# Transformer layer with conditioned modulation, two gated feed-forward blocks and attention

A Trainium2 kernel in Tile, and a series of changes to it. Each change is traced through the code, then its result is given.

The kernel runs one layer: a modulated gated feed-forward block, attention with two kinds of heads, and a second feed-forward block, with layer norms and gates computed from the condition `c`. Large products use seven block products in place of eight, and each fp32 operand is split into a high and a low part that `mm3` multiplies in three passes into PSUM. The modulation columns `modc` come from `ada_mul`, which multiplies rows of `adaT` with the activated condition; most of these blocks are queued in `rest` and paced into `gate_up` by `more_ada`. All SBUF tiles come from tagged rings with a fixed number of slots and all PSUM tiles from eight banks. Tile derives the waits from the tile accesses, and a tile waits for a slot of its tag until an earlier holder's last access is over.

## The inputs

The reference program's inputs, by name, type and shape:

~~~text
x: float32 [1, 1024, 1024]
c: float32 [1, 1024]
w_ada: float32 [1, 1024, 9216]
b_ada: float32 [1, 9216]
ffn1_w_gate: float32 [1, 1024, 2816]
ffn1_w_up: float32 [1, 1024, 2816]
ffn1_w_down: float32 [1, 2816, 1024]
w_in: float32 [1, 1024, 2312]
b_forget: float32 [1, 8]
swa_sinks: float32 [1, 8]
grp_gain: float32 [1, 1024]
w_out: float32 [1, 1024, 1024]
ffn2_w_gate: float32 [1, 1024, 2816]
ffn2_w_up: float32 [1, 1024, 2816]
ffn2_w_down: float32 [1, 2816, 1024]
ln1_g: float32 [1, 1024]
ln1_b: float32 [1, 1024]
ln2_g: float32 [1, 1024]
ln2_b: float32 [1, 1024]
ln3_g: float32 [1, 1024]
ln3_b: float32 [1, 1024]
~~~

## The kernel

This version passes the check below. Parts that the changes do not touch are left out, as marked.

~~~python
import math
import concourse.bass as bass
import concourse.tile as tile
from concourse import mybir
from concourse._compat import with_exitstack
F32 = mybir.dt.float32
F32R = mybir.dt.float32r
AF = mybir.ActivationFunctionType
ALU = mybir.AluOpType
PSUM = bass.MemoryType.PSUM
DRAM = bass.MemoryType.DRAM
P = 128
D = 1024
S = 1024
HT = 512
KD = D // P
NT = S // P
DFF = 2816
NF = DFF // P
NG = NF // 2
HD = 64
NH = 8
ALPHA = 2.0 ** 0.25
LN_EPS = 1e-5
RMS_EPS = 1e-6
BIG = 1e30
QS = 1.0 / math.sqrt(HD)
NV1 = 5 * HD
NV2 = 5 * HD + NH
TAIL = 2
LOOK = 1
SECOND = 3
EARLY = 3
RATIO = 1.25
RATIO2 = 0.3
KEEP = 8
RING = dict(h=(14, 8192), z=(4, 4096), q=(4, 4096), w=(6, 4096), u=(6, 2048), t=(7, 2048), b=(2, 4096))
BANK = dict(mm=3, o=1, y=2, tp=2)
@with_exitstack
def layer_kernel(ctx, tc, xT, x, c, adaT, adab, wg1, wu1, wd1, wqk, wv1, wv2, bf, sinks,
                 gain, wout, wg2, wu2, wd2, lnrow, lncol, consts, albias, out):
    nc = tc.nc
    V, A, G, T, DMA = nc.vector, nc.scalar, nc.gpsimd, nc.tensor, nc.sync
    sb = ctx.enter_context(tc.tile_pool(name="sb", bufs=1))
    ps = ctx.enter_context(tc.tile_pool(name="ps", bufs=1, space=PSUM))
    dr = ctx.enter_context(tc.tile_pool(name="dr", bufs=1, space=DRAM))
    uid = [0]
    def mk(pool, shape, dt, tag, bufs):
        uid[0] += 1
        return pool.tile(shape, dt, tag=tag, name=f"{tag}_{uid[0]}", bufs=bufs)
    def st(tag, shape, dt=F32):
        assert 4 * math.prod(shape[1:]) <= RING[tag][1], (tag, shape)
        return mk(sb, shape, dt, tag, RING[tag][0])
    def const(shape, name, dt=F32):
        return sb.tile(shape, dt, tag=name, name=name, bufs=1)
    def small(shape, tag, bufs=2):
        return mk(sb, shape, F32, "s_" + tag, bufs)
    def psum(tag):
        return mk(ps, [P, HT], F32, tag, BANK[tag])
    def dram(shape, name, dt=F32):
        return dr.tile(shape, dt, tag=name, name=name, bufs=1)
# ... lines 62 to 65 left out
    nhalf = const([P, 8], "nhalf")
    bcol = const([P, 72], "bcol")
    modc = const([P, 72], "modc")
    lnc = const([P, 6, KD], "lnc")
    gaincol = const([P, KD], "gaincol")
    bfb = const([P, NH], "bfb")
    sinkb = const([P, NH], "sinkb")
    nsink = const([P, NH], "nsink")
    def mod(m):
        return modc[:, m * KD:(m + 1) * KD]
    def mod_b(m):
        return bcol[:, m * KD:(m + 1) * KD]
    def split(hi, lo, src):
        A.copy(hi, src)
        V.tensor_tensor(lo, src, hi.bitcast(F32), ALU.subtract)
    def mm3(o, lh, ll, rh, rl, start, stop, more=False):
        T.matmul(o, lh, rh, start=start, stop=False, skip_group_check=more)
        T.matmul(o, lh, rl, start=False, stop=False, skip_group_check=more)
        T.matmul(o, ll, rh, start=False, stop=stop, skip_group_check=more)
    def halves(t):
        return [t[:, :HT], t[:, HT:]]
    def htiles():
        return [st("h", [P, 4, HT], F32R) for _ in range(2)]
    silu = st("b", [P, D])
    def ada_mul(w, j):
        m = j // KD
        s = 0.125 if m in (2, 8) else 0.5
        V.tensor_tensor_reduce(w, w, silu, scale=s, scalar=bcol[:, j:j + 1], op0=ALU.mult,
                               op1=ALU.add, accum_out=modc[:, j:j + 1])
    def ada_block(m, d):
        j = m * KD + d
        w = st("q", [P, D])
        DMA.dma_start(w, adaT[j * P:(j + 1) * P, :])
        ada_mul(w, j)
    gate_row = dram([3, KD, P], "gate_row")
    def gate_store(i, m):
        pt = psum("tp")
        T.transpose(pt[:KD, :P], mod(m), ident)
        r = small([32, P], "row", 1)[:KD]
        A.copy(r, pt[:KD, :P])
        DMA.dma_start(gate_row[i], r)
    def gate_load(i):
        g = st("b", [P, D])
        DMA.dma_start(g, gate_row[i].rearrange("a b -> (a b)").partition_broadcast(P))
        return g
    def rows2(i, scale=None, ring="h"):
        rr = [st("b", [P, D]) for _ in range(2)] if ring == "b" else [st("h", [P, 2, D])]
        rr = rr if ring == "b" else [rr[0][:, q] for q in range(2)]
        for q in range(2):
            DMA.dma_start(rr[q], lnrow[i + q].partition_broadcast(P))
            if scale is not None:
                A.mul(rr[q], rr[q], scale)
        return rr
    begun_stats = {}
    def ln_early(k, src):
        begun_stats[k] = small([P, 2, 6], "bn2", 4)
        V.bn_stats(begun_stats[k][:, 1], src[:, HT:])
# ... lines 123 to 135 left out
    def ln_norm(src, k=None):
        mv, rs = ln_stats(src, k)
        V.tensor_scalar(src, src, mv[:, 0:1], rs, op0=ALU.subtract, op1=ALU.mult)
    def fold_mod(i, msh, msc, name):
        scc = const([P, KD], name + "_sc")
        shc = const([P, KD], name + "_sh")
        V.tensor_tensor(scc, lnc[:, 2 * i], mod(msc), ALU.mult)
        V.tensor_tensor(shc, lnc[:, 2 * i + 1], mod(msc), ALU.mult)
        V.tensor_tensor(shc, shc, mod(msh), ALU.add)
        return scc, shc
    def ht_chunk(zn, m, d, dst):
        pt = psum("tp")
        for k in range(4):
            T.transpose(pt[:, k * P:(k + 1) * P], zn[k][:, d * P:(d + 1) * P], ident)
        A.activation(dst, pt, AF.Identity, bias=m[1][:, d:d + 1], scale=m[0][:, d:d + 1])
    ANAMES = ("A11", "S1", "A12", "A22", "S2", "S3", "S4")
    aT = [dram([7, NG, P, HT], f"aT{i}") for i in range(2)]
    def a_store(ai, g, a):
        def store(n, src, eng=DMA):
            i = ANAMES.index(n)
            eng.dma_start(aT[ai][i:i + 2, g].rearrange("q p c -> p q c"), src.rearrange("p (q c) -> p q c", q=2))
        (a11, a21), (a12, a22) = halves(a[0]), halves(a[1])
        s = st("b", [P, S])
        s4 = st("t", [P, HT])
        s2, s3 = halves(s)
        V.tensor_tensor(s3, a11, a21, ALU.subtract)
        V.tensor_tensor(a21, a21, a22, ALU.add)
# ... lines 163 to 167 left out
        DMA.dma_start(aT[ai][6, g], s4)
    def t_sum(n, hd, ops, d, eng):
        b11, b12 = halves(hd[d])
        b21, b22 = halves(hd[d + 4])
        if n == "T1":
            t = b11
            eng.tensor_tensor(t, b12, b11, ALU.subtract)
        elif n == "T2":
            t = st("t", [P, HT])
            eng.tensor_tensor(t, b22, b11, ALU.subtract)
        elif n == "T3":
            t = b12
            eng.tensor_tensor(t, b22, b12, ALU.subtract)
        else:
            t = b21
            eng.tensor_tensor(t, b21, ops["sT2", d], ALU.subtract)
        ops["s" + n, d] = t
    def t_split(n, ops, d):
        if n not in ops:
            ops[n] = htiles()
        split(ops[n][0][:, d], ops[n][1][:, d], ops["s" + n, d])
    ORDER = (1, 6, 2, 5, 7, 3, 4)
    ORDER0 = (6, 5, 3, 7, 4)
    def w_ops(w, c, order=ORDER):
        r = {}
        for i in range(2 if 6 in order else 1):
            for k in range(2):
                t = st("u", [P, 4 * P])
                DMA.dma_start(t, w[c + i, :, 4 * k:4 * k + 4, :].rearrange("p a b -> p (a b)"))
                r[i, k] = t
        res = {}
        def put(name, src):
            o = st("w", [P, 2, 4 * P], F32R)
            split(o[:, 0], o[:, 1], src)
            res[name] = o
        src = {1: r[0, 0], 2: r[0, 1], 3: r[0, 1], 4: r.get((1, 1)), 7: r.get((1, 0))}
        for i in order:
            if i in (5, 6) and 5 not in src:
                s1, s2 = st("t", [P, 4 * P]), st("t", [P, 4 * P])
                V.tensor_tensor(s1, r[1, 0], r[1, 1], ALU.add)
                V.tensor_tensor(s2, s1, r[0, 0], ALU.subtract)
                src[5], src[6] = s1, s2
            if i == 7:
                V.tensor_tensor(r[1, 0], r[0, 0], r[1, 0], ALU.subtract)
            if i == 3:
                V.tensor_tensor(r[0, 1], r[0, 1], s2, ALU.subtract)
            put(i, src[i])
        return res
    BOP = {1: "B11", 2: "B21", 3: "B22", 4: "T4", 5: "T1", 6: "T2", 7: "T3"}
    BANKS = "y mm y o mm y mm".split()
    def product(i, wo, ops, bank):
        p = psum(bank)
        w, (bh, bl) = wo[i], ops[BOP[i]]
        for d in range(4):
            ds = slice(d * P, (d + 1) * P)
            mm3(p, w[:, 0, ds], w[:, 1, ds], bh[:, d], bl[:, d], d == 0, d == 3)
        return p
    beside = []
    class Seven:
        def __init__(self, ops, use):
            self.ops, self.use, self.n, self.wo = ops, use, 0, {}
        def run(self, order, hold=None):
            for i in order:
                p = product(i, self.wo, self.ops, BANKS[self.n])
                self.n += 1
                mark = None
                if i == 1:
                    self.p1, self.c11 = halves(st("b", [P, S])) if hold == "b" else [st("t", [P, HT])] * 2
                    if hold == "t":
                        self.c11 = st("t", [P, HT])
                    A.copy(self.p1, p)
                elif i == 2:
                    mark = V.tensor_tensor(self.c11, p, self.p1, ALU.add)
                    if not hold:
                        self.use(0, 0, self.c11)
                elif i == 6:
                    self.u2 = st("t", [P, HT])
                    mark = V.tensor_tensor(self.u2, p, self.p1, ALU.add)
                elif i == 5:
                    self.u4 = st("t", [P, HT])
                    mark = V.tensor_tensor(self.u4, p, self.u2, ALU.add)
                elif i == 7:
                    t = st("t", [P, HT])
                    V.tensor_tensor(t, p, self.u4, ALU.add)
                    mark = V.tensor_tensor(self.u2, p, self.u2, ALU.add)
                    self.use(1, 1, t)
                elif i == 3:
                    t = self.u4 if self.c11 is self.p1 else st("t", [P, HT])
                    mark = V.tensor_tensor(t, p, self.u4, ALU.add)
                    self.use(0, 1, t)
                else:
                    mark = V.tensor_tensor(self.u2, p, self.u2, ALU.add)
                    self.use(1, 0, self.u2)
                if beside and mark is not None:
                    beside[0](mark.ins)
    def gu_pair(ops):
        a = []
        def use_gate(j, hf, t):
            if not a:
                a.extend(st("z", [P, S]) for _ in range(2))
            s = halves(a[j])[hf]
            A.activation(s, t, AF.Tanh, scale=0.5)
            V.scalar_tensor_tensor(s, s, 1.0, t, op0=ALU.add, op1=ALU.mult)
        def use_up(j, hf, t):
            s = halves(a[j])[hf]
            V.tensor_tensor(s, s, t, ALU.mult)
        return a, Seven(ops, use_gate), Seven(ops, use_up)
    def gate_up(wg, wu, ops, ai, g0, wo, a=None, begun=()):
        ahead = list(begun)
        def order_of(s):
            return ORDER0 if s.n else ORDER
        def go(s):
            if s.n:
                s.use(0, 0, s.c11)
            s.run(order_of(s))
        for g in range(g0, NG):
            prev = a
            a, sg, su = ahead.pop(0) if ahead else gu_pair(ops)
            sg.wo.update(wo)
            su.wo.update(w_ops(wu, 2 * g, order_of(su)))
            go(sg)
            if prev:
                a_store(ai, g - 1, prev)
            wo = w_ops(wg, 2 * g + 2, order_of(ahead[0][1]) if ahead else ORDER) if g + 1 < NG else None
            go(su)
        a_store(ai, NG - 1, a)
    DOWN = (("A11", "B11"), ("A12", "B21"), ("S2", "T2"), ("S1", "T1"), ("S4", "B22"), ("S3", "T3"), ("A22", "T4"))
    PBANKS = {0: "tp tp y y", 1: "mm mm mm o", 5: "mm mm mm o"}
    AHEAD = 6
    def down(ai, wd, gate, alpha, load, steps_a, tail=TAIL, early=None):
        cols = [slice(0, HT), slice(HT, D)]
        raw = {}
        mixed = {}
        def home(kind, g):
# ... lines 302 to 314 left out
        def weight(kind, g):
            if kind in ("B11", "B21"):
                return home(kind, g)
            b11, b21, b22, b12 = (raw.get((k, 0, g)) for k in ("B11", "B21", "B22", "B12"))
            if kind == "T2":
                V.tensor_tensor(b11, b12, b11, ALU.subtract)
                t = st("t", [P, HT])
                V.tensor_tensor(t, b22, b11, ALU.subtract)
                V.tensor_tensor(b21, b21, t, ALU.subtract)
                return t
            if kind == "T1":
                V.tensor_tensor(b12, b22, b12, ALU.subtract)
            return {"T1": b11, "B22": b22, "T3": b12, "T4": b21}[kind]
        def operands(an, bn, g, ring):
            if ring == "h":
                t = st("h", [P, 2, 2, HT], F32R)
                a, w = t[:, 0], t[:, 1]
            else:
                a, w = (st(q, [P, 2, HT], F32R) for q in (ring[0], ring[-1]))
            r = st("u", [P, HT])
            DMA.dma_start(r, aT[ai][ANAMES.index(an), g])
            split(a[:, 0], a[:, 1], r)
            split(w[:, 0], w[:, 1], weight(bn, g))
            return a, w
        def stash():
            return st("h", [P, 4, HT])
        def add_to(xt, k, n, s, src=None):
            y = xt[k][:, cols[n]]
            V.tensor_tensor(s, s if src is None else src, gate[:, cols[n]], ALU.mult)
            V.scalar_tensor_tensor(y, y, alpha, s, op0=ALU.mult, op1=ALU.add)
        def ring(i, g):
            if i < 4:
                return "zw"
            return "h" if (g >= NG - tail if i == 6 else i > 4 and g % 2 == 0) else "w"
        plan = [(i, g) for i in range(7) for g in range(NG)]
        made = []
        def get(i, g):
            while len(made) < min(i * NG + g + 1 + (LOOK if i < 5 else 3), len(plan)):
                j, h = plan[len(made)]
                if len(made) >= AHEAD and coming:
                    home(*coming.pop(0))
                made.append(operands(*DOWN[j], h, ring(j, h)))
            return made[i * NG + g]
        todo = []
        xs = []
        sets = {}
        def pop():
            if todo:
                for f in todo.pop(0):
                    f()
        for i in range(7):
            if i in PBANKS:
                sets[i in (1, 5)] = [psum(q) for q in PBANKS[i].split()]
            banks = sets[i in (1, 5, 6)]
            more = i not in PBANKS
            def mul(a, w, g, k):
                mm3(banks[k], a[:, 0, k * P:(k + 1) * P], a[:, 1, k * P:(k + 1) * P], w[:, 0], w[:, 1],
                    g == 0 and not more, g == NG - 1, more)
            tl = tail if i == 6 else 1
            for g in range(NG - tl):
# ... lines 375 to 377 left out
                if i in (0, 4) and 2 <= g < 6:
                    if g == 2:
                        xs.append([])
                    xs[-1].append(load(i // 4, g - 2))
                pop()
            aw = [get(i, g) for g in range(NG - tl, NG)]
# ... lines 384 to 391 left out
            for k in range(4):
# ... lines 393 to 403 left out
                elif i == 6:
                    for _ in range(3):
                        pop()
                    s = xs[1][k][:, cols[0]]
                    V.tensor_tensor(b, b, gate[:, cols[0]], ALU.mult)
                    V.tensor_tensor(s, s, b, ALU.add)
            if i == 1:
                todo = [[lambda k=k: add_to(xs[0], k, 0, c[:, k])] for k in range(4)]
            elif i == 4:
                todo = [[lambda k=k, b=banks[k]: add_to(xs[0], k, 1, c[:, k], b)] for k in range(4)] + steps_a(xs[0])
            elif i == 5:
                def second(k):
                    V.tensor_tensor(u4[:, k], u4[:, k], p7[:, k], ALU.add)
                    add_to(xs[1], k, 1, u4[:, k])
                    if early:
                        early(k, xs[1][k])
                z = [[lambda k=k: second(k)] for k in range(4)]
                z += [[lambda k=k: add_to(xs[1], k, 0, u[:, k])] for k in range(4)]
                for j in range(8):
                    if j < len(todo):
                        todo[j] = z[j] + todo[j]
                    else:
                        todo.append(z[j])
        while todo:
            pop()
        return xs[1]
    for n in range(2):
        cs = slice(n * HT, (n + 1) * HT)
        DMA.dma_start(silu[:, cs], c[0, cs].partition_broadcast(P))
        th = st("t", [P, HT])
        A.activation(th, silu[:, cs], AF.Tanh, scale=0.5)
        V.scalar_tensor_tensor(silu[:, cs], th, 1.0, silu[:, cs], op0=ALU.add, op1=ALU.mult)
    DMA.dma_start(bcol, adab)
    for m in (1, 4, 7, 2, 5, 8):
        V.tensor_scalar(mod_b(m), mod_b(m), 1.0, 0.25 if m in (2, 8) else 1.0, op0=ALU.add, op1=ALU.mult)
    def weight_std(w, c, tag):
        res = []
        full = None if tag == "t" else [st(tag, [P, KD, P], F32R) for _ in range(2)]
        def load(k):
            r = st("u", [P, 4, P])
            DMA.dma_start(r, w[c, :, 4 * k:4 * k + 4, :])
            if full:
                hi, lo = (f[:, 4 * k:4 * k + 4] for f in full)
            else:
                hi, lo = (st(tag, [P, 4, P], F32R) for _ in range(2))
            split(hi, lo, r)
            res.extend((hi[:, d], lo[:, d]) for d in range(4))
        return res, load
    def weight_all(w, c, tag):
        res, load = weight_std(w, c, tag)
        load(0)
        load(1)
        return res
    def start_ffn1():
        ops = {}
        hd = []
        blk = {}
        w0 = w1 = None
        p0 = [[psum("mm"), psum("mm")], [psum("mm"), psum("o")]]
        p1 = [[psum("y"), psum("y")], [psum("tp"), psum("tp")]]
        ada = {}
        def fetch(d):
            if d < KD:
                ada[d] = st("h", [P, 2, D])
                for m in range(2):
                    j = m * KD + d
                    DMA.dma_start(ada[d][:, m], adaT[j * P:(j + 1) * P, :])
                hd.append(st("z" if d < 4 else "q", [P, S]))
                DMA.dma_start(hd[d], xT[d * P:(d + 1) * P, :])
        def modulation(d):
            if d < KD:
                for m in range(2):
                    ada_mul(ada[d][:, m], m * KD + d)
        fetch(0)
        modulation(0)
        for d in range(KD):
            t = hd[d]
            if d:
                fetch(d + 1)
            if d in (0, SECOND):
                if d == 0:
                    w0 = [weight_std(wg1, 0, "w"), weight_std(wu1, 0, "w")]
                for _, load in w0:
                    load(d > 0)
            if d == 0:
                fetch(1)
            A.activation(t, t, AF.Identity, bias=modc[:, d:d + 1], scale=modc[:, KD + d:KD + d + 1])
            if d % 4 == 0:
                for hf in range(2):
                    blk[d // 4, hf] = htiles()
            for hf in range(2):
                hi, lo = blk[d // 4, hf]
                split(hi[:, d % 4], lo[:, d % 4], halves(t)[hf])
            if d in (0, SECOND):
                if d == 0:
                    w1 = [weight_std(wg1, 1, "w"), weight_std(wu1, 1, "t")]
                for _, load in w1:
                    load(d > 0)
            modulation(d + 1)
            for w, p in ((w0, p0), (w1, p1)):
                for q in range(2):
                    for hf in range(2):
                        hi, lo = blk[d // 4, hf]
                        mm3(p[q][hf], *w[q][0][d], hi[:, d % 4], lo[:, d % 4], d == 0, d == KD - 1)
            if d >= 4:
                for n in ("T1", "T2", "T3", "T4"):
                    t_sum(n, hd, ops, d - 4, V)
                for n in ("T1", "T2"):
                    t_split(n, ops, d - 4)
        ops["B11"], ops["B21"], ops["B22"] = blk[0, 0], blk[1, 0], blk[1, 1]
        a = []
        for j, p in enumerate((p0, p1)):
            a.append(st("z", [P, S]))
            for hf in range(2):
                t = halves(a[j])[hf]
                A.activation(t, p[0][hf], AF.Tanh, scale=0.5)
                V.scalar_tensor_tensor(t, t, 1.0, p[0][hf], op0=ALU.add, op1=ALU.mult)
                V.tensor_tensor(t, t, p[1][hf], ALU.mult)
        wo = w_ops(wg1, 2)
        for n in ("T3", "T4"):
            for d in range(4):
                t_split(n, ops, d)
        return ops, wo, a
    ops1, wo1, a1 = start_ffn1()
    DMA.dma_start(ident, consts[0])
    DMA.dma_start(upper, consts[1])
    DMA.dma_start(cmask, consts[2])
    DMA.dma_start(lnc, lncol)
    DMA.dma_start(gaincol, gain)
    DMA.dma_start(bfb, bf[0].partition_broadcast(P))
    DMA.dma_start(sinkb, sinks[0].partition_broadcast(P))
    V.memset(ones, 1.0)
    V.memset(nhalf, -0.5)
    V.tensor_scalar(nsink, sinkb, -1.0, None, op0=ALU.mult)
    rest = [(m, d) for m in range(2, 9) for d in range(KD)]
    rows_due = []
    pace = [0, 0]
    def more_ada(after, every):
        pace[0] += every
        if pace[0] < 120:
            return
        pace[0] -= 120
        while rows_due:
            gate_store(*rows_due.pop(0))
        if rest:
            m, d = rest.pop(0)
            with tc.issue_after(after):
                ada_block(m, d)
            if d == KD - 1 and m in (2, 5, 8):
                rows_due.append(((2, 5, 8).index(m), m))
    def last_rows():
        while rows_due:
            gate_store(*rows_due.pop(0))
    beside.append(lambda ins: more_ada(ins, 57))
    gate_up(wg1, wu1, ops1, 0, 1, wo1, a1)
    beside.clear()
    last_rows()
    xpark = [dram([S, D], f"xpark{i}") for i in range(2)]
    def tok(t):
        return slice(t * P, (t + 1) * P)
    def load_x1(hf, k):
        zt = st("qz"[hf], [P, D])
        DMA.dma_start(zt, x[tok(hf * 4 + k), :])
        return zt
    def affine(zt, rows):
        V.tensor_tensor(zt, zt, rows[0], ALU.mult)
        V.tensor_tensor(zt, zt, rows[1], ALU.add)
    def park_zn(zt, hf, k, rows, park):
        affine(zt[k], rows)
        DMA.dma_start(park[tok(hf * 4 + k), :], zt[k])
    def ln_steps(zt, hf, m, dst, split_to, park=None):
        def norm(k):
            ln_norm(zt[k], k if hf else None)
            if park is not None:
                DMA.dma_start(park[tok(hf * 4 + k), :], zt[k])
        def chunk(d):
            t = dst(d)
            ht_chunk(zt, m, d, t)
            split_to(d, t)
        return [lambda k=k: norm(k) for k in range(4)] + [lambda d=d: chunk(d) for d in range(KD)]
    def run_all(steps):
        for s in steps:
            s()
    h2 = {0: [], 1: []}
    def h2_split(hf):
        def f(d, t):
            if d % 4 == 0:
                h2[hf].append(htiles())
            hi, lo = h2[hf][d // 4]
            if d % 2:
                A.copy(hi[:, d % 4], t)
            else:
                V.tensor_copy(hi[:, d % 4], t)
            V.tensor_tensor(lo[:, d % 4], t, hi[:, d % 4].bitcast(F32), ALU.subtract)
        return f
    def h2c(hf, d):
        hi, lo = h2[hf][d // 4]
        return hi[:, d % 4], lo[:, d % 4]
    def t_tile(d):
        return st("t", [P, HT])
    mod2 = fold_mod(0, 3, 4, "m2")
    xa = []
    def steps1(z):
        xa.extend(z)
        s = ln_steps(z, 0, mod2, t_tile, h2_split(0))
        return [[f] for f in s[:4]] + [[]] * 3 + [[f] for f in s[4:]]
    xb = down(0, wd1, gate_load(0), ALPHA, load_x1,
              steps1, early=ln_early)
    vd = dram([10, P, NT, P], "vd")
    fz = const([P, NT, NH], "fz")
    def wv_load(src, ncol):
        r = []
        def load(d0, nk):
            w = st("h", [P, 2, nk, ncol], F32R)
            for k in range(nk):
                s = st("u", [P, ncol])
                DMA.dma_start(s, src[:, d0 + k, :])
                A.copy(w[:, 0, k], s)
                V.tensor_tensor(w[:, 1, k], s, w[:, 0, k].bitcast(F32), ALU.subtract)
                r.append((w[:, 0, k], w[:, 1, k]))
        return r, [lambda a=a: load(*a) for a in ((0, 3), (3, 3), (6, 2))]
    wva, load_a = wv_load(wv1, NV1)
    wvb, load_b = wv_load(wv2, NV2)
# ... lines 627 to 631 left out
    for hf in range(2):
        for pz, (w, ncol) in enumerate(((wva, NV1), (wvb, NV2))):
            for k in range(4):
                t = hf * 4 + k
                p = psum("y" if hf + pz == 0 and k < 2 else "mm")
                for d in range(KD):
                    hi, lo = h2c(hf, d)
                    mm3(p[:, :ncol], hi[:, k * P:(k + 1) * P], lo[:, k * P:(k + 1) * P],
                        w[d][0], w[d][1], d == 0, d == KD - 1)
                vs = st("w", [P, 5, P], F32R)
# ... lines 642 to 652 left out
    def flat(t):
        return t.rearrange("p a b -> p (a b)")
# ... lines 655 to 707 left out
    def q_stack(ci, e, tag):
        s = st(tag, [P, S], F32R)
        for q in range(2):
            DMA.dma_start(s[q * HD:(q + 1) * HD].bitcast(F32), qkd[ci][q, e * HD:(e + 1) * HD, :])
        return s
    def k_stack(ci, e, tag):
        r = []
        for q in range(2):
            s = st(tag, [P, S], F32R)
            for i in range(2):
                DMA.dma_start(s[i * HD:(i + 1) * HD].bitcast(F32), qkd[ci][q, e * HD:(e + 1) * HD, :])
            r.append(s)
        return r
    def v_load(h0):
        v = st("h", [P, 2, NT, P], F32R)
        for e in range(2):
            DMA.dma_start(v[:, e].bitcast(F32), vd[h0 + e])
        return v
    rd_d = [dram([n, NT, P], f"rd{i}") for i, n in enumerate((4, 4, 2, 2, 2, 2))]
    ond = [dram([P, S], f"ond{i}") for i in range(8)]
    def recip_rows(den, n, dst):
        V.reciprocal(den, den)
        pt = psum("tp")
        T.transpose(pt[:n, :P], den, ident)
        r = small([32, P], "row", 1)[:n]
        A.copy(r, pt[:n, :P])
        DMA.dma_start(dst.rearrange("a b c -> (a b) c"), r)
    def normalise(on, src, ssq, rt):
        for e in range(2):
            DMA.dma_start(rt[e * HD:(e + 1) * HD, :],
                          src[e].rearrange("a b -> (a b)").partition_broadcast(HD))
        V.tensor_tensor(on, on, rt, ALU.mult)
        A.activation(rt, on, AF.Square)
        V.tensor_tensor(ssq, ssq, rt, ALU.add)
    def grp_rstd(ssq, name):
        r = const([P, NT], name)
        pt = psum("tp")
        for t in range(NT):
            T.matmul(pt[:, t:t + 1], ssq[:, tok(t)], ones[:, :1], start=True, stop=True)
        V.tensor_scalar(r, pt[:, :NT], 1.0 / 512, RMS_EPS, op0=ALU.mult, op1=ALU.add)
        G.tensor_tensor(r, r, nhalf[:, :NT], ALU.pow)
        return r
    def half_rows(e):
        return slice(e * HD, (e + 1) * HD), slice((1 - e) * HD, (2 - e) * HD)
# ... lines 752 to 754 left out
    credit = [0.0]
    def load_o(pair, src=None):
        o = st("h", [P, 2, S], F32R)
        if src is None:
            for n in range(2):
                r = st("u", [P, HT])
                DMA.dma_start(r, ond[pair][:, n * HT:(n + 1) * HT])
                split(o[:, 0, n * HT:(n + 1) * HT], o[:, 1, n * HT:(n + 1) * HT], r)
        else:
            split(o[:, 0], o[:, 1], src)
        return o
    def out_w(k, n):
        cs = slice(n * HT, (n + 1) * HT)
        r = st("u", [P, HT])
        DMA.dma_start(r, wout[k * P:(k + 1) * P, cs])
        V.scalar_tensor_tensor(r, r, gaincol[:, k:k + 1], late_c["g"][:, cs], op0=ALU.mult, op1=ALU.mult)
        w = st("w", [P, 2, HT], F32R)
        split(w[:, 0], w[:, 1], r)
        return w
    z2 = []
    def out_unit(os, ws, rst, t, zs):
        p = psum("y")
        for j in range(4):
            mm3(p, os[j][:, 0, tok(t)], os[j][:, 1, tok(t)], ws[j][:, 0], ws[j][:, 1], j == 0, j == 3)
        V.scalar_tensor_tensor(zs, p, rst[:, t:t + 1], zs, op0=ALU.mult, op1=ALU.add)
    def fill(cost):
        credit[0] += cost * RATIO
        while filler and credit[0] >= filler[0][0]:
            c, f = filler.pop(0)
            credit[0] -= c * (1.0 if c > 3 else RATIO / RATIO2)
            f()
    def due(n):
        while projected[0] < n:
            filler.pop(0)[1]()
    projected = [0]
    def add_proj():
        parts = []
        def run(k):
            if not k:
                parts.extend(proj())
            parts[k]()
            projected[0] += k
        filler.extend([(5.1, lambda: run(0)), (5.1, lambda: run(1))])
    def out_init():
        late_c["r"] = grp_rstd(ssq_a, "rA")
        late_c["g"] = gate_load(1)
    def add_out(n):
        ws = []
        def run(t):
            if not t:
                ws.extend(out_w(k, n) for k in range(4))
            if n and t >= NT - KEEP:
                out_unit(oa, ws, late_c["r"], t, z2[t][:, HT:])
                return
            zs = st("u", [P, HT])
            DMA.dma_start(zs, xpark[0][tok(t), n * HT:(n + 1) * HT])
            out_unit(oa, ws, late_c["r"], t, zs)
            DMA.dma_start(zpark[tok(t), n * HT:(n + 1) * HT], zs)
        filler.extend((2.6, lambda t=t: run(t)) for t in range(NT))
    swa = {}
    def swa_init(g):
        r = "zq"[g]
        ks = k_stack(4, g, r)
        qs = [q_stack(2 * g + hh // 2, hh % 2, ("zzqq", "zzzz")[g][hh]) for hh in range(4)]
        ab = st("b", [P, 4, 256])
        DMA.dma_start(ab, albias[4 * g:4 * g + 4].rearrange("h p k -> p h k"))
        swa[g] = dict(ks=ks, qs=qs, ab=ab, mneg=small([P, 4, NT], "mneg"), den=small([P, 4, NT], "den4"))
# ... lines 822 to 874 left out
    def swa_finish(g):
# ... lines 876 to 881 left out
        recip_rows(flat(den), 4 * NT, rd_d[g])
        def rest():
            rt = st("h", [P, 2, S])
            for pp in range(2):
                normalise(on[:, pp], rd_d[g][2 * pp:2 * pp + 2], ssq_a, rt[:, pp])
                DMA.dma_start(ond[2 * g + pp], on[:, pp])
        later.append(rest)
    fox = {}
    def fox_init(pr, e):
        ring = "zq"[e]
        if e == 0:
            fox[pr] = dict(den=small([P, 2, NT], "den2"))
        d = fox[pr]
        d["ks", e] = k_stack(9 + pr, e, ring)
        cb = d["cb", e] = st(ring, [P, S])
        DMA.dma_start(cb, cum_d[2 * pr + e].rearrange("a b -> (a b)").partition_broadcast(P))
        d["qs", e] = q_stack(5 + pr, e, ring)
    def fox_scores(pr, e, q0):
        def strip(i):
# ... lines 901 to 912 left out
            L = (i + 1) * P
# ... lines 914 to 954 left out
            def muls():
                T.matmul(po[:, c0:], vt, ph[:, c0:], start=j == 0, stop=False)
                T.matmul(po[:, c0:], vt, pl[:, c0:], start=False, stop=j == q0 + 3)
# ... lines 958 to 968 left out
    def fox_finish(pr):
        d = fox[pr]
        on, rt = d["on"][:, 0], d["on"][:, 1]
        recip_rows(flat(d["den"]), 2 * NT, rd_d[2 + pr])
        def rest():
            normalise(on, rd_d[2 + pr], ssq_b, rt)
            if pr < 3:
                DMA.dma_start(ond[4 + pr], on)
        later.append(rest)
    def mix(a, b):
        na, nb = len(a), len(b)
        r = sorted([((k + 0.5) / na, 0, f) for k, f in enumerate(a)] + [((k + 0.5) / nb, 1, f) for k, f in enumerate(b)],
                   key=lambda x: x[:2])
        for x in r:
            x[2]()
# ... lines 984 to 1009 left out
    kept = filler[len(filler) - KEEP:]
    del filler[len(filler) - KEEP:]
    credit[0] = 0.0
    units = [(pr, e, q0) for pr in range(4) for e in range(2) for q0 in (4, 0)]
# ... lines 1014 to 1018 left out
    for k, u in enumerate(units):
        nxt = []
        if k and k + 2 < len(units) and units[k + 2][2]:
            if not units[k + 2][1]:
                due(7 + 2 * units[k + 2][0])
            fox_init(*units[k + 2][:2])
        if k + 1 < len(units):
            nxt = fox_scores(*units[k + 1])
        if later:
# ... lines 1028 to 1035 left out
    for t in range(0, NT, 2):
        zz = st("h", [P, 2, D])
        for k in (t, t + 1):
            if k < NT - KEEP:
                DMA.dma_start(zz[:, k - t], zpark[tok(k), :])
            else:
                DMA.dma_start(zz[:, k - t, :HT], zpark[tok(k), :HT])
                DMA.dma_start(zz[:, k - t, HT:], xpark[0][tok(k), HT:])
            z2.append(zz[:, k - t])
    for c, f in kept:
        f()
    rB = grp_rstd(ssq_b, "rB")
    ob = [load_o(4 + pr) for pr in range(3)] + [load_o(7, on_last)]
    mod3 = fold_mod(1, 6, 7, "m3")
    hd = []
    ops2 = {}
    def h3_dst(hf):
        def f(d):
            if hf == 0:
                hd.append(st("z" if d < 4 else "q", [P, S]))
            return halves(hd[d])[hf]
        return f
    def h3_split(hf):
        def f(d, t):
            n = "B%d%d" % (d // 4 + 1, hf + 1)
            if n[2] == "2":
                return
            if d % 4 == 0:
                ops2[n] = htiles()
            split(ops2[n][0][:, d % 4], ops2[n][1][:, d % 4], t)
        return f
# ... lines 1067 to 1075 left out
    early = []
    begun = [gu_pair(ops2), gu_pair(ops2)]
    for s, w, g, ring in ((begun[0][1], wg2, 0, "b"), (begun[0][2], wu2, 0, "b"), (begun[1][1], wg2, 1, "t"))[:EARLY]:
        s.wo.update(w_ops(w, 2 * g, (1, 2)))
        early.append(lambda s=s, ring=ring: s.run((1, 2), ring))
    wo2 = w_ops(wg2, 0, ORDER0)
    steps = ln_steps(z2[4:], 1, mod3, h3_dst(1), h3_split(1), xpark[1])
    run_all(steps[:8])
    run_all(steps[8:])
    run_all(early)
    for d in range(4):
        for n in ("T1", "T2"):
            t_sum(n, hd, ops2, d, V)
        t_split("T2", ops2, d)
    for d in range(4):
        t_split("T1", ops2, d)
        t_sum("T4", hd, ops2, d, V)
    ops2["B22"] = htiles()
    for d in range(4):
        split(ops2["B22"][0][:, d], ops2["B22"][1][:, d], halves(hd[d + 4])[1])
        t_sum("T3", hd, ops2, d, V)
    for n in ("T3", "T4"):
        for d in range(4):
            t_split(n, ops2, d)
    beside.append(lambda ins: more_ada(ins, 10))
    gate_up(wg2, wu2, ops2, 1, 0, wo2, begun=begun)
    beside.clear()
    assert not rest
    last_rows()
    r2 = []
    def load_x2(hf, k):
        if not r2:
            r2.extend(rows2(2, ALPHA))
        zs = st("qz"[hf], [P, D])
        DMA.dma_start(zs, xpark[1][tok(hf * 4 + k), :])
        affine(zs, r2)
        return zs
    r3 = []
    def final_a(zt):
        sc = {}
        def stats(k):
            if not r3:
                r3.extend(rows2(4))
            nb, rs = small([P, 1], "nb", 4), small([P, 1], "rs", 4)
            s1, s2, nm, ve = (q[:, j:j + 1] for q in [small([P, 2, 6], "bn", 2)[:, 0]] for j in range(4))
            A.activation(zt[k], zt[k], AF.Identity, accum_out=s1)
            V.tensor_scalar(nm, s1, -1.0 / D, None, op0=ALU.mult)
            A.activation(st("b", [P, D]), zt[k], AF.Square, bias=nm, accum_out=s2)
            V.tensor_scalar(ve, s2, 1.0 / D, LN_EPS, op0=ALU.mult, op1=ALU.add)
            G.tensor_tensor(rs, ve, nhalf[:, :1], ALU.pow)
            V.tensor_tensor(nb, nm, rs, ALU.mult)
            sc[k] = rs, nb
        def apply(k):
            rs, nb = sc[k]
            for cs in (slice(0, HT), slice(HT, D)):
                y = zt[k][:, cs]
                A.activation(y, y, AF.Identity, bias=nb, scale=rs)
                V.tensor_tensor(y, y, r3[0][:, cs], ALU.mult)
                V.tensor_tensor(y, y, r3[1][:, cs], ALU.add)
            DMA.dma_start(out[tok(k), :], zt[k])
        return [[lambda k=k: stats(k)] for k in range(4)] + [[lambda k=k: apply(k)] for k in range(4)]
    def final_b(zt):
        sc = {}
        def apply(k):
            mv, rs = sc[k]
            for n in range(2):
                cs = slice(n * HT, (n + 1) * HT)
                y = zt[k][:, cs]
                if k in (0, 1, 2) and n == 0:
                    nb = small([P, 1], "nb", 4)
                    V.scalar_tensor_tensor(nb, mv[:, 0:1], -1.0, rs, op0=ALU.mult, op1=ALU.mult)
                    A.activation(y, y, AF.Identity, bias=nb, scale=rs)
                    V.tensor_tensor(y, y, r3[0][:, cs], ALU.mult)
                    V.tensor_tensor(y, y, r3[1][:, cs], ALU.add)
                    continue
                V.scalar_tensor_tensor(y, y, mv[:, 0:1], r3[0][:, cs], op0=ALU.subtract, op1=ALU.mult)
                V.scalar_tensor_tensor(y, y, rs, r3[1][:, cs], op0=ALU.mult, op1=ALU.add)
                if k == 3:
                    DMA.dma_start(out[tok(4 + k), cs], y)
            if k < 3:
                DMA.dma_start(out[tok(4 + k), :], zt[k])
        for k in range(4):
            sc[k] = ln_stats(zt[k], k)
        for k in range(4):
            apply(k)
    final_b(down(1, wd2, gate_load(2), 1.0, load_x2, final_a, 7, ln_early))
def _layout(inp):
    import numpy as np
    g = {k: np.asarray(v) for k, v in inp.items()}
    ca = np.ascontiguousarray
    def kxm(w):
        n = w.shape[1] // P
        return ca(w.reshape(KD, P, n, P).transpose(2, 1, 0, 3))
    def col(v):
        return ca(v.reshape(-1, P).T)
# ... lines 1171 to 1175 left out
    o["adaT"] = ca(g["w_ada"][0].T)
    o["adab"] = col(g["b_ada"][0])
    o["wg1"], o["wu1"], o["wd1"] = kxm(g["ffn1_w_gate"][0]), kxm(g["ffn1_w_up"][0]), ca(g["ffn1_w_down"][0])
    o["wqk"] = kxm(np.concatenate([w_in[:, 0:640], w_in[:, 768:1792]], axis=1))
    vb, va, f = w_in[:, 1792:2304], w_in[:, 640:768], w_in[:, 2304:2312]
# ... lines 1181 to 1184 left out
    o["wout"] = ca(g["w_out"][0])
    o["wg2"], o["wu2"], o["wd2"] = kxm(g["ffn2_w_gate"][0]), kxm(g["ffn2_w_up"][0]), ca(g["ffn2_w_down"][0])
    ln = [g[k][0] for k in ("ln1_g", "ln1_b", "ln2_g", "ln2_b", "ln3_g", "ln3_b")]
    o["lnrow"] = ca(np.stack(ln))
# ... lines 1189 to 1199 left out
def kernel(**inputs):
    import concourse.bacc as _bacc
    from concourse.bass_utils import run_bass_kernel_spmd as _run
    arrays = _layout(inputs)
    nc = _bacc.Bacc("TRN2", target_bir_lowering=False, num_devices=1)
    args = [nc.dram_tensor("in_" + k, a.shape, mybir.dt.from_np(a.dtype), kind="ExternalInput").ap()
            for k, a in arrays.items()]
    args.append(nc.dram_tensor("out_0", (S, D), F32, kind="ExternalOutput").ap())
    with tile.TileContext(nc) as tc:
        layer_kernel(tc, *args)
    r = _run(nc, [{"in_" + k: a for k, a in arrays.items()}], core_ids=[0])
    return r.results[0]["out_0"].reshape(1, S, D)
~~~

## The check

Each version is built for the chip and then run in the instruction-level simulator with its race detector on. The run must end, and the outputs must be finite and agree with the reference within bounds. A version can fail by a data race (a PSUM bank conflict among them), a semaphore race, a deadlock, NaN or inf, wrong values, a read of memory that it has not written, or a refusal by the build. The simulator fills memory that was never written with NaN and refuses most reads of bytes that still belong to an earlier tile. Tile gives a tile its slot at its first write; tiles of one tag take their slots in the order in which the code first writes them, while other ready work may be reordered; a deadlock over slots is found when the kernel is built.

## Change 1, to the kernel above

This one passes the check and is taken as given; a later change starts from it.

~~~diff
--- before.py
+++ after.py
@@ -226,6 +226,16 @@
     class Seven:
         def __init__(self, ops, use):
             self.ops, self.use, self.n, self.wo = ops, use, 0, {}
+            self.done = False
+        def direct(self, w, blk):
+            self.done = True
+            for j in range(2):
+                for hf in range(2):
+                    p = psum(BANKS[2 * j + hf])
+                    for d in range(KD):
+                        hi, lo = blk[d // 4, hf]
+                        mm3(p, *w[j][d], hi[:, d % 4], lo[:, d % 4], d == 0, d == KD - 1)
+                    self.use(j, hf, p)
         def run(self, order, hold=None):
             for i in order:
                 p = product(i, self.wo, self.ops, BANKS[self.n])
@@ -277,6 +287,8 @@
         def order_of(s):
             return ORDER0 if s.n else ORDER
         def go(s):
+            if s.done:
+                return
             if s.n:
                 s.use(0, 0, s.c11)
             s.run(order_of(s))
~~~

## Change 2, on top of change 1

~~~diff
--- before.py
+++ after.py
@@ -86,11 +86,12 @@
         return [t[:, :HT], t[:, HT:]]
     def htiles():
         return [st("h", [P, 4, HT], F32R) for _ in range(2)]
-    silu = st("b", [P, D])
+    cond = [st("b", [P, D])]
+    silu = cond[0]
     def ada_mul(w, j):
         m = j // KD
         s = 0.125 if m in (2, 8) else 0.5
-        V.tensor_tensor_reduce(w, w, silu, scale=s, scalar=bcol[:, j:j + 1], op0=ALU.mult,
+        V.tensor_tensor_reduce(w, w, cond[-1], scale=s, scalar=bcol[:, j:j + 1], op0=ALU.mult,
                                op1=ALU.add, accum_out=modc[:, j:j + 1])
     def ada_block(m, d):
         j = m * KD + d
@@ -441,13 +442,16 @@
         return xs[1]
     for n in range(2):
         cs = slice(n * HT, (n + 1) * HT)
-        DMA.dma_start(silu[:, cs], c[0, cs].partition_broadcast(P))
+        A.dma_start(silu[:, cs], c[0, cs].partition_broadcast(P))
+    A.dma_start(bcol, adab)
+    for n in range(2):
+        cs = slice(n * HT, (n + 1) * HT)
         th = st("t", [P, HT])
         A.activation(th, silu[:, cs], AF.Tanh, scale=0.5)
         V.scalar_tensor_tensor(silu[:, cs], th, 1.0, silu[:, cs], op0=ALU.add, op1=ALU.mult)
-    DMA.dma_start(bcol, adab)
-    for m in (1, 4, 7, 2, 5, 8):
+    def bias_ready(m):
         V.tensor_scalar(mod_b(m), mod_b(m), 1.0, 0.25 if m in (2, 8) else 1.0, op0=ALU.add, op1=ALU.mult)
+    bias_ready(1)
     def weight_std(w, c, tag):
         res = []
         full = None if tag == "t" else [st(tag, [P, KD, P], F32R) for _ in range(2)]
@@ -471,20 +475,20 @@
         hd = []
         blk = {}
         w0 = w1 = None
-        p0 = [[psum("mm"), psum("mm")], [psum("mm"), psum("o")]]
-        p1 = [[psum("y"), psum("y")], [psum("tp"), psum("tp")]]
+        p0 = [[psum("y"), psum("y")], [psum("tp"), psum("tp")]]
+        p1 = [[psum("mm"), psum("mm")], [psum("mm"), psum("o")]]
         ada = {}
         def fetch(d):
             if d < KD:
                 ada[d] = st("h", [P, 2, D])
-                for m in range(2):
+                for m in (1, 0):
                     j = m * KD + d
                     DMA.dma_start(ada[d][:, m], adaT[j * P:(j + 1) * P, :])
                 hd.append(st("z" if d < 4 else "q", [P, S]))
                 DMA.dma_start(hd[d], xT[d * P:(d + 1) * P, :])
         def modulation(d):
             if d < KD:
-                for m in range(2):
+                for m in (1, 0):
                     ada_mul(ada[d][:, m], m * KD + d)
         fetch(0)
         modulation(0)
@@ -499,11 +503,13 @@
                     load(d > 0)
             if d == 0:
                 fetch(1)
-            A.activation(t, t, AF.Identity, bias=modc[:, d:d + 1], scale=modc[:, KD + d:KD + d + 1])
             if d % 4 == 0:
                 for hf in range(2):
                     blk[d // 4, hf] = htiles()
             for hf in range(2):
+                if d == 0 or hf == 0:
+                    y = halves(t)[hf] if d == 0 else t
+                    A.activation(y, y, AF.Identity, bias=modc[:, d:d + 1], scale=modc[:, KD + d:KD + d + 1])
                 hi, lo = blk[d // 4, hf]
                 split(hi[:, d % 4], lo[:, d % 4], halves(t)[hf])
             if d in (0, SECOND):
@@ -513,16 +519,19 @@
                     load(d > 0)
             modulation(d + 1)
             for w, p in ((w0, p0), (w1, p1)):
-                for q in range(2):
-                    for hf in range(2):
+                for hf in range(2):
+                    for q in range(2):
                         hi, lo = blk[d // 4, hf]
                         mm3(p[q][hf], *w[q][0][d], hi[:, d % 4], lo[:, d % 4], d == 0, d == KD - 1)
             if d >= 4:
-                for n in ("T1", "T2", "T3", "T4"):
-                    t_sum(n, hd, ops, d - 4, V)
-                for n in ("T1", "T2"):
-                    t_split(n, ops, d - 4)
+                t_sum("T1", hd, ops, d - 4, V)
+                t_split("T1", ops, d - 4)
         ops["B11"], ops["B21"], ops["B22"] = blk[0, 0], blk[1, 0], blk[1, 1]
+        wd2 = [weight_all(wg1, c, "w") for c in (2, 3)]
+        for d in range(2):
+            t_sum("T2", hd, ops, d, V)
+            t_sum("T3", hd, ops, d, V)
+            t_split("T3", ops, d)
         a = []
         for j, p in enumerate((p0, p1)):
             a.append(st("z", [P, S]))
@@ -530,13 +539,22 @@
                 t = halves(a[j])[hf]
                 A.activation(t, p[0][hf], AF.Tanh, scale=0.5)
                 V.scalar_tensor_tensor(t, t, 1.0, p[0][hf], op0=ALU.add, op1=ALU.mult)
+            for hf in range(2):
+                t = halves(a[j])[hf]
                 V.tensor_tensor(t, t, p[1][hf], ALU.mult)
-        wo = w_ops(wg1, 2)
-        for n in ("T3", "T4"):
-            for d in range(4):
-                t_split(n, ops, d)
-        return ops, wo, a
-    ops1, wo1, a1 = start_ffn1()
+        for d in range(2, 4):
+            t_sum("T2", hd, ops, d, V)
+            t_sum("T3", hd, ops, d, V)
+            t_split("T3", ops, d)
+        for d in range(4):
+            t_split("T2", ops, d)
+            t_sum("T4", hd, ops, d, V)
+        pair = gu_pair(ops)
+        pair[1].direct(wd2, blk)
+        for d in range(4):
+            t_split("T4", ops, d)
+        return ops, a, pair
+    ops1, a1, pair1 = start_ffn1()
     DMA.dma_start(ident, consts[0])
     DMA.dma_start(upper, consts[1])
     DMA.dma_start(cmask, consts[2])
@@ -547,17 +565,19 @@
     V.memset(ones, 1.0)
     V.memset(nhalf, -0.5)
     V.tensor_scalar(nsink, sinkb, -1.0, None, op0=ALU.mult)
+    for m in (4, 7, 2, 5, 8):
+        bias_ready(m)
     rest = [(m, d) for m in range(2, 9) for d in range(KD)]
     rows_due = []
-    pace = [0, 0]
-    def more_ada(after, every):
+    pace = [-57 * 12, 0]
+    def more_ada(after, every, keep=0):
         pace[0] += every
         if pace[0] < 120:
             return
         pace[0] -= 120
         while rows_due:
             gate_store(*rows_due.pop(0))
-        if rest:
+        if len(rest) > keep:
             m, d = rest.pop(0)
             with tc.issue_after(after):
                 ada_block(m, d)
@@ -567,9 +587,12 @@
         while rows_due:
             gate_store(*rows_due.pop(0))
     beside.append(lambda ins: more_ada(ins, 57))
-    gate_up(wg1, wu1, ops1, 0, 1, wo1, a1)
+    gate_up(wg1, wu1, ops1, 0, 1, {}, a1, [pair1])
     beside.clear()
     last_rows()
+    assert len(rest) == KD
+    silu_d = dram([D], "silu_d")
+    DMA.dma_start(silu_d, silu[0])
     xpark = [dram([S, D], f"xpark{i}") for i in range(2)]
     def tok(t):
         return slice(t * P, (t + 1) * P)
@@ -1109,7 +1132,9 @@
     for n in ("T3", "T4"):
         for d in range(4):
             t_split(n, ops2, d)
-    beside.append(lambda ins: more_ada(ins, 10))
+    cond.append(st("b", [P, D]))
+    DMA.dma_start(cond[-1], silu_d.partition_broadcast(P))
+    beside.append(lambda ins: more_ada(ins, 20))
     gate_up(wg2, wu2, ops2, 1, 0, wo2, begun=begun)
     beside.clear()
     assert not rest
~~~

The change computes the gate half of the second gate/up pair with `direct`, reorders the start-up, and moves the last modulation blocks into the second `gate_up` with a reloaded copy of `silu`. Two things are to be checked: whether the paced `more_ada` calls leave exactly `KD` entries in `rest` at the assert, and whether tag `b` can give `cond[-1]` a slot beside the tiles held by `begun`.

In `run`, product 1 leaves `mark` at `None` and the other six set it, so a pass over `ORDER` calls `beside[0]` six times. The first `gate_up` covers g = 1 to 10. At g = 1 the gate half has `done` set, so only `su` runs: 6 calls. The other nine trips make 9 × 12 = 108. The 114 calls add 6498 to a `pace[0]` of −684, giving 5814, and each pop costs 120: 48 pops. `rest` began with 7 × 8 = 56 entries, so 8 = `KD` remain.

Tag `b` has two slots. `silu` is copied to `silu_d`, and from the append on `ada_mul` reads `cond[-1]`. The two `Seven` objects of `begun[0]` ran with hold "b" and occupy both slots when `cond[-1]` is due. The gate's tile is last read at g = 0 by `s.use(0, 0, s.c11)` and by product 6's addition of `self.p1`. Neither needs `cond[-1]`, whose first `ada_mul` comes at the fourth mark (54 + 4 × 20 = 134), after product 6. The up tile is freed likewise before `a_store` takes `s` at g = 1.

Verdict: it passes the check.

Result: the version passed the check.

## Change 3, on top of change 2

~~~diff
--- before.py
+++ after.py
@@ -488,7 +488,7 @@
                 DMA.dma_start(hd[d], xT[d * P:(d + 1) * P, :])
         def modulation(d):
             if d < KD:
-                for m in (1, 0):
+                for m in range(2):
                     ada_mul(ada[d][:, m], m * KD + d)
         fetch(0)
         modulation(0)
@@ -503,6 +503,7 @@
                     load(d > 0)
             if d == 0:
                 fetch(1)
+            A.activation(t, t, AF.Identity, bias=modc[:, d:d + 1], scale=modc[:, KD + d:KD + d + 1])
             if d % 4 == 0:
                 for hf in range(2):
                     blk[d // 4, hf] = htiles()
@@ -586,7 +587,7 @@
     def last_rows():
         while rows_due:
             gate_store(*rows_due.pop(0))
-    beside.append(lambda ins: more_ada(ins, 57))
+    beside.append(lambda ins: more_ada(ins, 57, KD))
     gate_up(wg1, wu1, ops1, 0, 1, {}, a1, [pair1])
     beside.clear()
     last_rows()
~~~

The change computes the shift before the scale in `modulation`, adds a whole-tile `A.activation` on `t` before the `htiles` step, and passes `KD` as `keep` to `more_ada`. Two things are to be checked: whether each `hd[d]` has the scale and shift from `modc` applied exactly once before `split` reads it, and whether `rest` holds exactly `KD` entries at the assert.

`modulation(d)` fills the columns `modc[:, d:d + 1]` and `modc[:, KD + d:KD + d + 1]` by two separate `ada_mul` calls, and both stand before trip d uses them, so their order is free. The added line then scales and shifts the whole of `t`, which is `hd[d]`, in place. The loop over `hf` still holds `if d == 0 or hf == 0:` with `A.activation(y, y, AF.Identity, ...)` and the same bias and scale. For d = 0, `y` is each half in turn; for d = 1 to 7 it is all of `t` at hf = 0. With scale s and shift b, every element becomes s(sx + b) + b in place of sx + b. `split` reads that value, and `t_sum` builds its sums from the same tiles.

The second place holds: 114 marks give 5814 / 120, so 48 pops. Nine entries stand before the last pop, more than `KD`, and eight remain.

The assert passes, but every gate and up product of the first block starts from an input modulated twice. The residual, which `load_x1` reads from `x`, escapes.

Verdict: it gives wrong values.

Result: the version gave wrong values.

~~~text
output 0 (1, 1024, 1024): relative error 2.278e-01 (under 2e-2 is asked for); farthest at (0, 169, 786): 11.391273498535156 for 24.726741790771484
~~~

## Change 4, on top of change 2

~~~diff
--- before.py
+++ after.py
@@ -475,13 +475,13 @@
         hd = []
         blk = {}
         w0 = w1 = None
-        p0 = [[psum("y"), psum("y")], [psum("tp"), psum("tp")]]
-        p1 = [[psum("mm"), psum("mm")], [psum("mm"), psum("o")]]
+        p0 = [[psum("mm"), psum("mm")], [psum("mm"), psum("o")]]
+        p1 = [[psum("y"), psum("y")], [psum("tp"), psum("tp")]]
         ada = {}
         def fetch(d):
             if d < KD:
                 ada[d] = st("h", [P, 2, D])
-                for m in (1, 0):
+                for m in range(2):
                     j = m * KD + d
                     DMA.dma_start(ada[d][:, m], adaT[j * P:(j + 1) * P, :])
                 hd.append(st("z" if d < 4 else "q", [P, S]))
@@ -586,7 +586,7 @@
     def last_rows():
         while rows_due:
             gate_store(*rows_due.pop(0))
-    beside.append(lambda ins: more_ada(ins, 57))
+    beside.append(lambda ins: more_ada(ins, 57, KD))
     gate_up(wg1, wu1, ops1, 0, 1, {}, a1, [pair1])
     beside.clear()
     last_rows()
~~~

The change swaps the PSUM tags of `p0` and `p1`, loads the shift block before the scale block in `fetch`, and passes `KD` as `keep` to `more_ada`. Two things are to be checked: whether the banks that `direct` takes are released by reads of `p0` and `p1` that do not wait on `direct`, and whether `rest` holds exactly `KD` entries at the assert.

`direct` asks for `psum(BANKS[2 * j + hf])`, and `BANKS` begins y, mm, y, o. With the swapped tags `p1[0]` holds both `y` slots, while `p0` holds all three `mm` slots and the one `o`. The loop over `(p0, p1)` reads `p[0][hf]` in the Tanh and the `scalar_tensor_tensor`, and `p[1][hf]` in the multiplication; it stands before `pair[1].direct(wd2, blk)`. Those reads need the finished sums and two `z` slots for `a`. The slots come from `hd[0]` and `hd[1]`, last read by `t_split("T3", ops, d)` for d = 0 and 1, ahead of the loop. No link of this chain waits on `direct`, so its four tiles get their banks. The reordered loads in `fetch` fill different parts `ada[d][:, m]`, and each `ada_mul` depends on the part it reads.

The first `gate_up` makes 6 calls at g = 1, where the gate half is done, and 108 after that. From −684, 114 × 57 brings 5814, which pays for 48 pops. Before the last one nine entries remain, above `keep` = 8, so it goes ahead. Of 56 entries exactly `KD` are left.

Verdict: it passes the check.

Result: the version passed the check.

## Change 5, to the kernel above

~~~diff
--- before.py
+++ after.py
@@ -429,13 +429,16 @@
         return xs[1]
     for n in range(2):
         cs = slice(n * HT, (n + 1) * HT)
-        DMA.dma_start(silu[:, cs], c[0, cs].partition_broadcast(P))
+        A.dma_start(silu[:, cs], c[0, cs].partition_broadcast(P))
+    A.dma_start(bcol, adab)
+    for n in range(2):
+        cs = slice(n * HT, (n + 1) * HT)
         th = st("t", [P, HT])
         A.activation(th, silu[:, cs], AF.Tanh, scale=0.5)
         V.scalar_tensor_tensor(silu[:, cs], th, 1.0, silu[:, cs], op0=ALU.add, op1=ALU.mult)
-    DMA.dma_start(bcol, adab)
-    for m in (1, 4, 7, 2, 5, 8):
+    def bias_ready(m):
         V.tensor_scalar(mod_b(m), mod_b(m), 1.0, 0.25 if m in (2, 8) else 1.0, op0=ALU.add, op1=ALU.mult)
+    bias_ready(1)
     def weight_std(w, c, tag):
         res = []
         full = None if tag == "t" else [st(tag, [P, KD, P], F32R) for _ in range(2)]
~~~

The change issues the `silu` and `bcol` loads from the scalar queue ahead of the tanh loop and puts the bias adjustment into `bias_ready`, which is called for 1. Two things are to be checked: whether both halves of `silu` have landed before the activations read them, and whether every `mod_b(m)` that needs the adjustment has it before `ada_mul` reads `bcol`.

`A.dma_start(silu[:, cs], ...)` writes the two halves of `silu`, and the Tanh activation in the second loop reads the same columns. Tile tracks both accesses of the tile and puts a wait on the DMA between them; the Trainium skill's page on DMA says that the full semaphore count means all the data has landed. The same tracking orders the `bcol` load before `bias_ready(1)`. The first place holds.

`bias_ready(1)` adjusts `mod_b(1)`, columns 8 to 15 of `bcol`. The old loop went over (1, 4, 7, 2, 5, 8); the new `def` only defines the step for the other five. `rest` covers m = 2 to 8, and `ada_block` calls `ada_mul`, which adds `bcol[:, j:j + 1]` as loaded. For m = 4 and 7 the one is missing, so `fold_mod(0, 3, 4, "m2")` multiplies the norm's gain by the bare scale. For m = 5 the gate lacks its one. For m = 2 and 8 the product is quartered by s = 0.125 against 0.5, while the bias is neither raised by one nor multiplied by 0.25. All three gates and both folded norms are therefore wrong in the output.

Verdict: it gives wrong values.

Result: the version gave wrong values.

~~~text
output 0 (1, 1024, 1024): relative error 1.272e+00 (under 2e-2 is asked for); farthest at (0, 513, 417): 52.81602096557617 for -9.463764190673828
~~~
